# A change to a kernel

A Trainium2 kernel in raw Bass. Each change is traced through the code before it is run; then its result is given, and at the end why.

## The inputs

From the reference program:

~~~python
D_MODEL = 1024
BATCH = 1
SEQ = 256
DEPTH = 1
CHUNK = 64
D_MIX = D_MODEL
CONV_WIDTH = D_MIX // 2
CONV_GROUPS = 8
CONV_K = 3
HGRN_WIDTH = D_MIX - CONV_WIDTH
HGRN_HEADS = 4
HGRN_DK = HGRN_WIDTH // HGRN_HEADS
HGRN_DV = HGRN_WIDTH // HGRN_HEADS
N_PROJ_SLOTS = 7
PROJ_WIDTH = 3 * CONV_WIDTH + 4 * HGRN_WIDTH
MEM_LEN = 256
XATTN_HEADS = 4
XATTN_HEAD_DIM = D_MODEL // XATTN_HEADS
N_GROUPS = 4
EXPERTS_PER_GROUP = 4
N_EXPERTS = N_GROUPS * EXPERTS_PER_GROUP
TOPK_IN_GROUP = 2
D_EXPERT = D_MODEL // 2
EPS = 1e-6
DEPTH_2 = 2
GRID_W = 64
CTX_LEN = 256
HEAD_DIM = 64
ROPE_BASE = 10000.0
NEG_INF = -1e30
Q_BLOCK = 128
NA_HEADS = 8
NA_WIN_R = 8
NA_WIN_C = 16
NA_QCB = 16
NA_KCB = 32
NA_WIDTH = NA_HEADS * HEAD_DIM
NA_SCALE = HEAD_DIM ** -0.5
MLA_HEADS = 8
MLA_Q_LORA = 384
MLA_KV_LORA = 256
MLA_NOPE = 64
MLA_ROPE = 32
MLA_V = 64
MLA_QK = MLA_NOPE + MLA_ROPE
MLA_WIDTH = MLA_HEADS * MLA_V
MLA_SCALE = MLA_QK ** -0.5
DIFF_HEADS = 4
DIFF_D = 64
DIFF_V = 2 * DIFF_D
def setup_inputs(seed=0):
    out = dict(first_inputs(seed))
    for name, value in second_inputs(seed + 1).items():
        if name != "x":
            out[name + "_2"] = value
    return out
def setup_inputs(seed=0):
    import zlib
    import numpy as np
    out = dict(_drawn_inputs(seed))
    spreads = {}
    factors = {'hgrn_norm': 3.447,
     'xattn_norm': 8.0,
     'mem_norm': 8.0,
     'b_group': 8.0,
     'b_expert': 8.0,
     'final_norm': 2.722,
     'norm_g_2': 2.725,
     'na_rpb_2': 8.0,
     'na_q_g_2': 8.0,
     'na_k_g_2': 8.0,
     'mla_cq_g_2': 8.0,
     'mla_ckv_g_2': 7.041,
     'mla_q_g_2': 8.0,
     'mla_k_g_2': 8.0,
     'diff_q_g_2': 8.0,
     'diff_k_g_2': 8.0,
     'diff_lk1_2': 5.16,
     'diff_lq2_2': 8.0,
     'diff_lk2_2': 3.119,
     'diff_subln_g_2': 3.832}
    for name, (base, spread) in spreads.items():
        noise = np.random.default_rng([zlib.crc32(name.encode()), seed]).standard_normal(out[name].shape)
        drawn = base * np.exp(spread * noise) if base else spread * noise
        out[name] = __import__('jax').numpy.asarray(drawn.astype(out[name].dtype))
    for name, factor in factors.items():
        out[name] = (out[name] * factor).astype(out[name].dtype)
    return out
~~~

## The kernel

This version passes the check below. Parts that the changes do not touch are left out, as marked.

~~~python
from contextlib import ExitStack
import math
import concourse.bass as bass
from concourse import mybir
F32 = mybir.dt.float32
F32R = mybir.dt.float32r
U32 = mybir.dt.uint32
ALU = mybir.AluOpType
ACT = mybir.ActivationFunctionType
X_AXIS = mybir.AxisListType.X
P = 128
D = 1024
# ... lines 13 to 17 left out
SLOT = KT_D * 512
RING = 4
# ... lines 20 to 26 left out
LAYERS = 2
UNITS = 8
# ... lines 29 to 33 left out
BRANCHES = ["na", "mla", "diff"]
# ... lines 35 to 62 left out
        self.sem, self.name, self.count, self.book = sem, name, 0, book
    def step(self, *key):
        self.count += 1
        self.book["now"][(self.name, key)] = self.count
        return 1
    def at(self, *key):
        return self.book["before"].get((self.name, key), 1) if self.book["before"] is not None else 1
# ... lines 70 to 72 left out
def weight_chunks(w):
    def cols(ap, c0, n):
        return ap[:, c0:c0 + n].rearrange("(k p) n -> p k n", p=P)
    before, after = [], []
    for part in [4, 3, 5, 6, 1, 2, 0]:
        before.append((("mix", part), cols(w["w_in"][0], 512 * part, 512), ("mix", part, 1)))
    for half in range(2):
        before.append((("mixout", half), cols(w["w_out"][0], 512 * half, 512), ("mixout", half, TT - 1)))
    for n in range(2):
        before.append((("xk", n), cols(w["w_kv"][0], 512 * n, 512), ("xk", n, 1)))
    for n in range(2):
        before.append((("xv", n), cols(w["w_kv"][0], D + 512 * n, 512), ("xv", n, TT - 1)))
    for n in range(2):
        before.append((("xq", n), cols(w["w_q"][0], 512 * n, 512), ("xq", n, 1)))
    for n in range(2):
        before.append((("xo", n), cols(w["w_o"][0], 512 * n, 512), ("xo", n, TT - 1)))
    for l in range(LAYERS):
        win = w["w_in_2"][l]
        def add(key, src, *last):
            after.append((key, src, last))
        def add_split(key, c0, n, *last, of=win):
            src = cols(of, c0, n)
            after.append(((*key, "s0"), src[:, 0:KT_S, :], ("first", *key)))
            after.append(((*key, "s1"), src[:, KT_S:KT_D, :], last))
        def add_conditioning(l, numbers):
            for n in numbers:
                add(("ada", l, n), cols(w["w_ada_2"][l], 512 * n, 512), "ada", l, n)
        if l == 0:
            add_conditioning(l, range(4))
        for b, branch in enumerate(BRANCHES):
            if branch == "mla":
# ... lines 104 to 106 left out
                add(("mla", l, "ukv"), cols(w["w_ukv_2"][l], 0, 1024), "mla", l, "ukv", 3, 1)
                add(("mla", l, "uq"), cols(w["w_uq_2"][l], 0, 768), "mla", l, "uq", 3, 1)
            else:
                for part, c0 in zip("kvq", (C_NAK, C_NAV, C_NAQ) if branch == "na" else (C_DK, C_DV, C_DQ)):
                    add_split((branch, l, part), c0, 512, branch, l, part, 3)
                add_split(("z", l, b), C_Z + 512 * b, 512, "z", l, b, 3)
            if branch == "diff" and l + 1 < LAYERS:
# ... lines 114 to 121 stand in the diff
    return before, after
def tiles_of(l, what):
    return [0, 1, 2, 3] if l < LAYERS - 1 or what == "kv" else [2, 3]
def attention_units(l):
    return [(t, u) for t in tiles_of(l, "q") for u in range(UNITS)]
def load_program(sp, k):
    w = k.w
    before, after = weight_chunks(w)
    def load(n, chunks, ring):
        key, src, _ = chunks[n]
# ... lines 132 to 134 left out
        dst = k.pool6[:, slot * SLOT:slot * SLOT + src.shape[1] * src.shape[2]]
        k.loads[slot] += 1
        k.landed[key] = (slot, 16 * k.loads[slot])
        k.chunk_floats[key] = src.shape[1] * src.shape[2]
        sp.dma_start(dst.rearrange("p (k n) -> p k n", k=src.shape[1]), src).then_inc(k.slot_loaded[slot], 16)
# ... lines 140 to 161 left out
    for slot in range(MOE_RING):
# ... lines 163 to 165 left out
        else:
            sp.wait_ge(k.scores_done.sem, k.scores_done.at("x", TT - 1, HEADS1 - 1))
# ... lines 168 to 201 left out
    def load_bias(l):
        for t in range(TT):
            for r in range(2):
                for h in range(8):
                    at = w["rpb"][l, h, 7 - 2 * t - r, 0:1]
                    src = bass.AP(tensor=at.tensor, offset=at.offset, ap=[[1, 64], [127, 4], [1, 64]])
                    dst = k.bias[64 * r:64 * r + 64, t, h, :].rearrange("p (a b) -> p a b", a=4)
                    sp.dma_start(dst, src).then_inc(k.bias_loaded, 16)
# ... lines 210 to 212 left out
    for n in range(len(after)):
        key = after[n][0]
        if key == ("out", 0, 1, "s0"):
            sp.wait_ge(k.merged.sem, k.merged.at(0, 2, 1, 3))
            load_layer_vectors(1)
            load_bias(1)
# ... lines 219 to 224 stand in the diff
    sp.wait_ge(k.stored, 16)
def tensor_program(pe, k):
    readers = {}
    def wait(signal, *key):
        pe.wait_ge(signal.sem, signal.at(*key))
    def use(bank, signal, *key):
        if bank in readers:
# ... lines 232 to 234 left out
    def weights(key, kt, cols):
        slot, value = k.landed[key]
        pe.wait_ge(k.slot_loaded[slot], value)
        return k.pool6[:, slot * SLOT:slot * SLOT + kt * cols].rearrange("p (k n) -> p k n", k=kt)
    def split_weights(key, cols):
        if key[0] in ("na", "diff") and key[2:] in (("v", "s1"), ("q", "s0"), ("q", "s1")) or key[0] == "z" and key[2] != 1:
# ... lines 241 to 243 left out
        slot, _ = k.landed[key]
        parts = (k.split_ring[:, slot, HALF:HALF + KT_S * cols], k.split_ring[:, slot, 0:KT_S * cols])
# ... lines 246 to 250 left out
    def gemm_split(key, cols, groups, middle=None, between=None, ready=None, lhs=None):
        left_hi, left_lo = lhs or (k.h_hi, k.h_lo)
        banks = {}
        for part in range(2):
            w_hi, w_lo = split_weights((*key, "s%d" % part), cols)
            for step, tile, reader in groups:
# ... lines 257 to 260 left out
                for c in range(KT_S):
                    kt = KT_S * part + c
                    h_hi, h_lo = left_hi[:, kt, P * tile:P * tile + P], left_lo[:, kt, P * tile:P * tile + P]
                    out = banks[tile][:, 0:cols]
# ... lines 265 to 279 left out
    def gemm_rows(key, kt, cols, lhs, groups, out_cols=None):
        wt = weights(key, kt, cols)
        for step, tile, c0, n, reader in groups:
# ... lines 283 to 298 left out
    def transposes(step, blocks, reader, width=P):
        flip[0] += 1
        bank = k.bank_of[step] = use("T%d" % (flip[0] % 2), *reader)
# ... lines 302 to 306 left out
        for half in range(2):
# ... lines 308 to 314 left out
    bank = use("T0", k.cols_ready)
    for n in range(2):
        mm = nc.tensor.transpose(bank[:, P * n:P * n + P], k.col_rows[:, n, :], k.ident)
    mm.then_inc(k.turned.sem, k.turned.step("cols"))
# ... lines 319 to 321 left out
    def level_scores(n):
# ... lines 323 to 327 left out
        if size == 128:
# ... lines 329 to 332 left out
            mm.then_inc(k.scores_done.sem, k.scores_done.step("level", n, 0))
            return
        for half in range(2):
# ... lines 336 to 340 left out
            mm.then_inc(k.scores_done.sem, k.scores_done.step("level", n, half))
# ... lines 342 to 353 left out
        bank = use("O%d" % t, k.hgrn_out, t)
# ... lines 355 to 366 left out
    for half in range(2):
# ... lines 368 to 384 left out
    def cross_scores(n):
        t, h = units[n]
        bank = k.bank_of["x", t, h] = use("S%d" % (n % 2), k.probs_ready, "x", t, h)
# ... lines 388 to 390 left out
        mm.then_inc(k.scores_done.sem, k.scores_done.step("x", t, h))
# ... lines 392 to 396 left out
        bank = k.bank_of["xo_bank", t, h] = use("O%d" % (n % 2), k.cross_out, t, h)
# ... lines 398 to 416 left out
    bank = k.bank_of["router",] = gemm_bank(k.routed)
# ... lines 418 to 423 left out
    bank = k.bank_of["places",] = gemm_bank(k.places_read)
# ... lines 425 to 430 left out
    for bank in sorted(readers):
# ... lines 432 to 453 left out
        for part, bank, sem, freed in ((0, gate_bank, k.pair_gate, k.pair_silu), (1, up_bank, k.pair_up, k.pair_hidden)):
# ... lines 455 to 476 left out
        for half in range(2):
# ... lines 478 to 498 left out
        for part, (sem, freed) in enumerate([(k.moe_gate, k.moe_silu), (k.moe_up, k.moe_hidden)]):
# ... lines 500 to 542 left out
        bank = k.bank_of["ada", l, n] = gemm_bank(k.ada_rows_ready, l, n)
# ... lines 544 to 556 left out
    for l in range(LAYERS):
        for t in range(4):
            turn_normed(("h", l), t)
        def project(branch, part, kind, cols=512):
# ... lines 561 to 570 left out
        def attention(branch):
            dim, vd = QK_DIM[branch], V_DIM[branch]
            todo = attention_units(l)
            def scores(n):
# ... lines 575 to 584 left out
                mm.then_inc(k.scores_done.sem, k.scores_done.step(branch, l, t, u))
# ... lines 586 to 601 left out
            for n in range(len(todo) + 1):
# ... lines 603 to 608 left out
                if branch == "diff" and l + 1 < LAYERS:
# ... lines 610 to 613 left out
        for b, branch in enumerate(BRANCHES):
            def gate_product():
                gemm_split(("z", l, b), 512, [(("z", l, b, t), t, (k.z_read, l, b, t)) for t in tiles_of(l, "q")])
            if branch == "mla":
                project("mla", "ckv", "kv", cols=288)
                project("mla", "cq", "q", cols=384)
                gate_product()
                for part, kind, n in (("ckv", "kv", 2), ("cq", "q", 3)):
                    for t in tiles_of(l, kind):
                        wait(k.latent_normed, l, part, t)
                        src = k.ckv_rows if part == "ckv" else k.cq_rows
                        transposes((part, l, t), [src[:, t, P * c:P * c + P] for c in range(n)], (k.latent_turned, l, part, t))
                wait(k.latent_turned, l, "cq", 3)
                gemm_rows(("mla", l, "ukv"), 2, 1024, lambda c, t: k.ckvt[:, c, P * t:P * t + P],
                          [(("mla", l, "ukv", t, half), t, 512 * half, 512, (k.proj_read, "mla", l, "ukv", t, half))
                           for t in tiles_of(l, "kv") for half in range(2)])
# ... lines 630 to 632 left out
            for t in tiles_of(l, "kv"):
                turn_heads(branch, "k", t)
            if branch == "mla":
                gemm_rows(("mla", l, "uq"), 3, 768, lambda c, t: k.cqt[:, c, P * t:P * t + P],
                          [(("mla", l, "uq", t, half), t, 384 * half, 384, (k.proj_read, "mla", l, "uq", t, half))
                           for t in tiles_of(l, "q") for half in range(2)])
# ... lines 639 to 641 left out
            for t in tiles_of(l, "q"):
# ... lines 643 to 645 left out
            def turn_branch():
                for t in tiles_of(l, "q"):
                    wait(k.branch_gated, l, b, t)
                    transposes(("o", l, b, t), [k.o[:, t, P * c:P * c + P] for c in range(4)], (k.branch_turned, l, b, t))
# ... lines 650 to 659 stand in the diff
                           middle=turn_branch if half == 0 else None, between=branch_product)
        for t in tiles_of(l, "q"):
            for half in range(2):
# ... lines 663 to 672 left out
        for half in range(2):
            gemm_split(("out", l, half), 512,
                       [(("out", l, half, t), t, (k.layer_done, "x", l, t, half)) for t in tiles_of(l, "q")],
                       ready=(lambda t: (k.y_split, l, t, 1)) if half == 0 else None, lhs=(k.y_hi, k.y_lo))
def scalar_program(act, k):
    nc = k.nc
    def wait(signal, *key):
        act.wait_ge(signal.sem, signal.at(*key))
    def activate(out, in_, func, **more):
        return nc.scalar.activation(out, in_, func, **more)
    wait(k.cols_ready)
    for n, name in enumerate(["c_2", "c_ctx_2"]):
        ins = activate(k.sc[:, :, n], k.cols[:, COLS[name]:COLS[name] + 8], ACT.Silu)
    ins.then_inc(k.silu_c.sem, k.silu_c.step())
    wait(k.lb_diff)
    activate(k.lb, k.lb_raw, ACT.Sigmoid).then_inc(k.lb_ready.sem, k.lb_ready.step())
    for pair in range(2):
        wait(k.gemm_done, "mix", 4, pair)
        at = slice(512 * pair, 512 * pair + 512)
        bank = k.bank_of["mix", 4, pair]
        activate(k.lf[:, at], bank, ACT.Sigmoid)
        activate(k.kk[:, at], bank, ACT.Sigmoid, scale=-1.0).then_inc(k.mix_read.sem, k.mix_read.step(4, pair))
    for pair in range(2):
        wait(k.gemm_done, "mix", 3, pair)
        activate(k.qq[:, 512 * pair:512 * pair + 512], k.bank_of["mix", 3, pair], ACT.Copy)\
            .then_inc(k.mix_read.sem, k.mix_read.step(3, pair))
    wait(k.f_ready)
    activate(k.lf, k.lf, ACT.Ln).then_inc(k.logf_ready.sem, k.logf_ready.step())
    for t in range(TT):
        wait(k.gemm_done, "mix", 5, t)
        activate(k.v[:, t, :], k.bank_of["mix", 5, t], ACT.Copy).then_inc(k.mix_read.sem, k.mix_read.step(5, t))
    def level_exp(n):
# ... lines 705 to 707 left out
        activate(k.level_e, k.level_d, ACT.Exp).then_inc(k.level_exp.sem, k.level_exp.step(n))
    for part, dst, func in [(6, k.silu_g, ACT.Silu), (1, k.cc, ACT.Copy)]:
# ... lines 710 to 712 left out
        for pair in range(2):
            wait(k.gemm_done, "mix", part, pair)
            activate(dst[:, 512 * pair:512 * pair + 512], k.bank_of["mix", part, pair], func)\
# ... lines 716 to 736 left out
    def cross_exp(n):
# ... lines 738 to 741 left out
        activate(k.probs[:, n % 2, 0:TOK], k.bank_of["x", t, h][:, 0:TOK], ACT.Exp, bias=k.nmax[:, n % 4:n % 4 + 1],
                 accum_out=k.psums[:, n % 4:n % 4 + 1]).then_inc(k.probs_ready.sem, k.probs_ready.step("x", t, h))
    cross_exp(0)
    for n, (t, h) in enumerate(units):
# ... lines 746 to 750 left out
        activate(k.probs_t[:, n % 2, 0:TOK], k.bank_of["xp", t, h][:, 0:TOK], ACT.Copy)\
            .then_inc(k.probs_turned.sem, k.probs_turned.step("x", t, h))
        wait(k.pv_done, "x", t, h)
        activate(k.t_out[:, 2 * h:2 * h + 2, P * t:P * t + P],
# ... lines 755 to 757 left out
    activate(k.route_ge, k.route_ge, ACT.Exp).then_inc(k.route_exp.sem, k.route_exp.step("group"))
    wait(k.route_diff, "expert")
    activate(k.route_ee, k.route_ee, ACT.Exp).then_inc(k.route_exp.sem, k.route_exp.step("expert"))
    def expert(e, first):
        for pair in range(2):
# ... lines 763 to 765 left out
            activate(k.moe_g[:, pair, :], k.all_banks[pair], ACT.Silu).then_inc(k.moe_silu, 1)
    def weights_out(p):
        act.wait_ge(k.pair_turned, p + 1)
        activate(k.weighted_t, k.all_banks[4][:, 0:TOK], ACT.Copy).then_inc(k.pair_weights, 1)
    def expert_pair(p, first, last):
# ... lines 771 to 773 left out
        activate(k.pair_g, k.all_banks[0], ACT.Silu).then_inc(k.pair_silu, 1)
        act.wait_ge(k.pair_h_turned, p + 1)
        activate(k.pair_ht, k.all_banks[6].rearrange("p (c n) -> p c n", c=4), ACT.Copy).then_inc(k.pair_h_ready, 1)
        act.wait_ge(k.pair_down, p + 1)
        for half in range(2):
            activate(k.down_rows[:, 512 * half:512 * half + 512], k.all_banks[2 + half], ACT.Copy).then_inc(k.pair_rows, 1)
# ... lines 780 to 788 left out
    with act.Else():
        expert(0, True)
        expert(1, False)
        with act.Fori(1, N_EXPERTS // 2) as i:
            for j in range(2):
                expert(2 * i + j, False)
    for l in range(LAYERS):
        wait(k.lam_dots, l)
        activate(k.lam2, k.lam2, ACT.Exp).then_inc(k.lam_exp.sem, k.lam_exp.step(l))
        def conditioning_rows(l, n):
            wait(k.gemm_done, "ada", l, n)
            if n >= 4:
                wait(k.turned, "ada t", min(l + 1, LAYERS - 1), n - 2)
            elif n >= 2:
                wait(k.turned, "ada t", l, n - 2)
            elif l > 0:
                wait(k.turned, "ada t", l - 1, n + 2)
            activate(k.ada_rows[:, n % 2, :], k.bank_of["ada", l, n], ACT.Copy)\
                .then_inc(k.ada_rows_ready.sem, k.ada_rows_ready.step(l, n))
        def high_parts(*keys):
            for key in keys:
                slot, value = k.landed[key]
                act.wait_ge(k.slot_loaded[slot], value)
                n = k.chunk_floats[key]
                activate(k.split_ring[:, slot, HALF:HALF + n], k.pool6[:, slot * SLOT:slot * SLOT + n], ACT.Copy)\
                    .then_inc(k.weights_high.sem, k.weights_high.step(*key))
        halves = lambda *key: [(*key, "s0"), (*key, "s1")]
        next_halves = {"na": [*halves("mla", l, "ckv"), ("mla", l, "cq", "s0")],
                       "mla": [*halves("diff", l, "k"), ("diff", l, "v", "s0")]}
        if l == 0:
            for n in range(4):
                conditioning_rows(l, n)
        high_parts(*halves("na", l, "k"))
        for t in range(4):
            wait(k.ht_ready, ("h", l), t, 1)
            activate(k.h_hi[:, :, P * t:P * t + P], k.h_new[:, t % 2], ACT.Copy)\
                .then_inc(k.h_high.sem, k.h_high.step(l, t))
        high_parts(("na", l, "v", "s0"))
        def middle_high(n, tiles, *keys):
            if n == len(tiles) // 2 - 1:
                high_parts(*keys)
        def project(branch, part, kind, *ahead):
            for n, t in enumerate(tiles_of(l, kind)):
                wait(k.gemm_done, branch, l, part, t)
                bank = k.bank_of[branch, l, part, t]
                if part == "v":
                    dst, src = k.v[:, t, :], bank
                elif part == "ckv":
                    dst, src = k.ckv_rows[:, t, :], bank[:, 0:288]
                elif part == "cq":
                    dst, src = k.cq_rows[:, t, :], bank[:, 0:384]
                else:
                    dst, src = k.head_rows[:, t, 0:512], bank
                    if part == "q" and t in tiles_of(l, "kv"):
                        wait(k.turned, branch, l, "k", t, 1)
                activate(dst, src, ACT.Copy).then_inc(k.proj_read.sem, k.proj_read.step(branch, l, part, t))
                middle_high(n, tiles_of(l, kind), *ahead)
        def gate(b):
            if b > 0:
                wait(k.merged, l, b - 1, 1, 3)
            for t in tiles_of(l, "q"):
                wait(k.gemm_done, "z", l, b, t)
                activate(k.sz[b][:, t, :], k.bank_of["z", l, b, t], ACT.Silu).then_inc(k.z_read.sem, k.z_read.step(l, b, t))
        def turn_heads(branch, part, t):
            dim = QK_DIM[branch]
            dst = k.qt if part == "q" else k.kt
            for g in range(2):
                wait(k.turned, branch, l, part, t, g)
                activate(dst[0:dim, 4 * g:4 * g + 4, P * t:P * t + P],
# ... lines 858 to 860 left out
        for b, branch in enumerate(BRANCHES):
            if branch == "mla":
                project("mla", "ckv", "kv", ("mla", l, "cq", "s1"))
                high_parts(("z", l, b, "s0"))
                project("mla", "cq", "q", ("z", l, b, "s1"))
                gate(b)
                for t in tiles_of(l, "kv"):
                    for half in range(2):
                        wait(k.gemm_done, "mla", l, "ukv", t, half)
                        bank = k.bank_of["mla", l, "ukv", t, half].rearrange("p (h d) -> p h d", h=4)
                        activate(k.head_rows[:, t, 384 * half:384 * half + 384].rearrange("p (h d) -> p h d", h=4)[:, :, 0:64],
                                 bank[:, :, 0:64], ACT.Copy)
                        activate(k.v[:, t, 256 * half:256 * half + 256].rearrange("p (h d) -> p h d", h=4),
                                 bank[:, :, 64:128], ACT.Copy)\
                            .then_inc(k.proj_read.sem, k.proj_read.step("mla", l, "ukv", t, half))
            else:
                project(branch, "k", "kv", (branch, l, "v", "s1"))
                high_parts((branch, l, "q", "s0"))
                project(branch, "v", "kv", (branch, l, "q", "s1"))
            for t in tiles_of(l, "kv"):
                turn_heads(branch, "k", t)
            if branch == "mla":
                for t in tiles_of(l, "q"):
                    for half in range(2):
                        wait(k.gemm_done, "mla", l, "uq", t, half)
                        activate(k.head_rows[:, t, 384 * half:384 * half + 384],
                                 k.bank_of["mla", l, "uq", t, half][:, 0:384], ACT.Copy)\
                            .then_inc(k.proj_read.sem, k.proj_read.step("mla", l, "uq", t, half))
            else:
                high_parts(("z", l, b, "s0"))
                project(branch, "q", "q", ("z", l, b, "s1"))
                gate(b)
            for t in tiles_of(l, "q"):
                turn_heads(branch, "q", t)
            todo = attention_units(l)
            def exp(n):
# ... lines 897 to 901 left out
                activate(k.probs[:, n % 2, 0:keys], k.bank_of[branch, l, t, u][:, 0:keys], ACT.Exp,
                         bias=k.nmax[:, n % 4:n % 4 + 1], accum_out=k.psums[:, n % 4:n % 4 + 1])\
                    .then_inc(k.probs_ready.sem, k.probs_ready.step(branch, l, t, u))
            def turned_probs(n):
                t, u = todo[n]
                keys = 512 if t >= 2 else TOK
                wait(k.turned, "p", branch, l, t, u)
                if n >= 2:
# ... lines 910 to 916 stand in the diff
                    exp(n)
                if n >= 1:
                    turned_probs(n - 1)
# ... lines 920 to 927 stand in the diff
                    .then_inc(k.branch_turned.sem, k.branch_turned.step(l, b, t))
            steps = [(half, t) for half in range(2) for t in tiles_of(l, "q")]
            for n, (half, t) in enumerate(steps):
                wait(k.gemm_done, "gm", l, b, half, t)
                if n >= 2:
                    wait(k.merged, l, b, *steps[n - 2])
# ... lines 934 to 942 stand in the diff
                high_parts(*next_halves[branch][1:])
        for t in tiles_of(l, "q"):
            for half in range(2):
                wait(k.turned, "y", l, t, half)
                activate(k.y_hi[:, 4 * half:4 * half + 4, P * t:P * t + P],
# ... lines 948 to 951 left out
        high_parts(*halves("out", l, 0), *halves("out", l, 1))
def vector_program(dve, k):
    nc = k.nc
    v = nc.vector
    def wait(signal, *key):
        dve.wait_ge(signal.sem, signal.at(*key))
# ... lines 958 to 961 left out
    def rstd(sums, n, *key):
        v.tensor_scalar(sums, sums, 1.0 / n, EPS, ALU.mult, ALU.add).then_inc(k.mean_squares.sem, k.mean_squares.step(*key))
        wait(k.rstd_ready, *key)
    def norm(what, tile, src):
        slot = tile % 2
        if slot in xn_reader:
            wait(k.turned, *xn_reader[slot])
        xn_reader[slot] = (what, tile, 1)
        then(v.tensor_tensor_reduce(out=k.xn[:, slot, :], in0=src, in1=src, scale=1.0, scalar=0.0, op0=ALU.mult,
                                    op1=ALU.add, accum_out=k.ss[:, 0:1]))
        rstd(k.ss[:, 0:1], D, what, tile)
        v.tensor_scalar(k.xn[:, slot, :], src, k.ss[:, 0:1], None, ALU.mult)\
            .then_inc(k.norm_rows.sem, k.norm_rows.step(what, tile))
        wait(k.norm_rows, what, tile)
    def ht_out(what, tile, at, gain, shift=None):
        for half in range(2):
# ... lines 978 to 981 left out
            src = k.bank_of[what, tile, half].rearrange("p (c t) -> p c t", c=4)
            ins = v.tensor_tensor(dst, src, gain[:, 4 * half:4 * half + 4].unsqueeze(2).to_broadcast([P, 4, P]), ALU.mult)
            if shift is not None:
                then(ins)
                ins = v.tensor_tensor(dst, dst, shift[:, 4 * half:4 * half + 4].unsqueeze(2).to_broadcast([P, 4, P]), ALU.add)
            ins.then_inc(k.ht_ready.sem, k.ht_ready.step(what, tile, half))
    def col(name, at, n):
        return k.cols[:, COLS[name] + at:COLS[name] + at + n]
    def group_norm(x3, groups, dim, scratch, *key):
        sq = scratch[:, 0:groups * dim].rearrange("p (g d) -> p g d", g=groups)
        then(v.tensor_tensor(sq, x3, x3, ALU.mult))
        then(v.tensor_reduce(k.ss[:, 0:groups], sq, X_AXIS, ALU.add))
# ... lines 994 to 999 left out
    wait(k.turned, "cols")
    v.tensor_copy(k.cols, k.banks["T0"][:, 0:2 * P]).then_inc(k.cols_ready.sem, k.cols_ready.step())
# ... lines 1002 to 1021 left out
        at = slice(TOK * h, TOK * h + TOK)
# ... lines 1023 to 1026 left out
        at = slice(P * n, P * n + P)
# ... lines 1028 to 1042 left out
    def take_scores(n):
        size = (LEVELS + [0])[n]
        if size == P:
            wait(k.scores_done, "level", n, 0)
# ... lines 1047 to 1049 left out
        for half in range(2):
            wait(k.scores_done, "level", n, half)
            dst = k.near_scores[:, 512 * half:512 * half + 512].rearrange("p (b t) -> p b t", b=4)
            src = k.banks["S%d" % half].rearrange("p (b t) -> p b t", b=4)
            v.copy_predicated(dst, mask.bitcast(U32), src).then_inc(k.scores_taken.sem, k.scores_taken.step(n, half))
# ... lines 1055 to 1102 left out
        for half in range(2):
# ... lines 1104 to 1116 left out
    def cross_max(n):
        t, h = units[n]
        wait(k.scores_done, "x", t, h)
# ... lines 1120 to 1152 left out
    v.tensor_tensor(lg, k.bank_of["router",][:, 0:40].rearrange("p (t n) -> p t n", t=TT),
                    k.router_b.unsqueeze(1).to_broadcast([P, TT, 20]), ALU.add).then_inc(k.routed.sem, k.routed.step())
# ... lines 1155 to 1222 left out
    def expert_pair(p, first, last):
# ... lines 1224 to 1230 left out
        for g in range(4):
# ... lines 1232 to 1236 left out
            v.tensor_tensor(at, at, k.all_banks[6 + g % 2], ALU.add).then_inc(k.pair_summed, 1)
    def expert(e, first):
# ... lines 1239 to 1245 left out
        for t in range(TT):
            for half in range(2):
# ... lines 1248 to 1252 left out
                v.scalar_tensor_tensor(out=at, in0=k.all_banks[4 + g], scalar=k.combine[:, t, bass.ds(e, 1)], in1=at,
                                       op0=ALU.mult, op1=ALU.add).then_inc(k.moe_added, 1)
# ... lines 1255 to 1272 left out
    for t in range(TT):
        xt = k.x_rows[:, t, :]
        then(v.tensor_tensor_reduce(out=k.xn[:, t, :], in0=xt, in1=xt, scale=1.0, scalar=0.0, op0=ALU.mult, op1=ALU.add,
# ... lines 1276 to 1279 left out
    all_rows = lambda t: k.ctx_rows[:, t, :] if t < 2 else k.x_rows[:, t - 2, :]
    def take_conditioning(l, n):
# ... lines 1282 to 1284 left out
        v.tensor_reduce(dst, groups, X_AXIS, ALU.add).then_inc(k.ada_taken.sem, k.ada_taken.step(l, n))
    def finish_conditioning(l):
        wait(k.ada_taken, l, 3)
        for who in range(2):
            then(v.tensor_tensor(k.shift[:, who, :], k.shift[:, who, :], col("b_ada_2", 24 * l, 8), ALU.add))
            then(v.tensor_tensor(k.gain[:, who, :], k.gain[:, who, :], col("b_ada_2", 24 * l + 8, 8), ALU.add))
            then(v.tensor_scalar(k.gain[:, who, :], k.gain[:, who, :], 1.0, None, ALU.add))
# ... lines 1292 to 1295 left out
    for l in range(LAYERS):
# ... lines 1297 to 1300 left out
        for n in range(2):
            then(v.tensor_tensor_reduce(out=k.lam_products, in0=row("diff_lq%d_2" % (n + 1)), in1=row("diff_lk%d_2" % (n + 1)),
                                        scale=1.0, scalar=0.0, op0=ALU.mult, op1=ALU.add, accum_out=k.lam2[:, n:n + 1]))
        lam_init = 0.8 - 0.6 * math.exp(-0.3 * l)
        v.tensor_scalar(row("diff_subln_g_2"), row("diff_subln_g_2"), 1.0 - lam_init, None, ALU.mult)\
            .then_inc(k.lam_dots.sem, k.lam_dots.step(l))
        wait(k.lam_exp, l)
        then(v.tensor_tensor(k.neg_lam, k.lam2[:, 1:2], k.lam2[:, 0:1], ALU.subtract))
        then(v.tensor_scalar(k.neg_lam, k.neg_lam, -lam_init, None, ALU.add))
        if l == 0:
            for n in range(4):
                take_conditioning(l, n)
# ... lines 1313 to 1319 stand in the diff
        ht_out(("h", l), 3, P * 3, k.gain[:, 0, :], k.shift[:, 0, :])
        def head_norm(branch, part, t):
            dim = QK_DIM[branch]
            if branch == "mla":
# ... lines 1324 to 1334 left out
        def low_parts(*keys):
            for key in keys:
                slot, _ = k.landed[key]
                n = k.chunk_floats[key]
                wait(k.weights_high, *key)
                v.tensor_tensor(k.split_ring[:, slot, 0:n], k.pool6[:, slot * SLOT:slot * SLOT + n],
                                k.split_ring[:, slot, HALF:HALF + n].bitcast(F32), ALU.subtract)\
                    .then_inc(k.weights_split_dve.sem, k.weights_split_dve.step(*key))
        for branch in BRANCHES:
            b = BRANCHES.index(branch)
            if branch == "mla":
                for part, kind, n, rows, dst, name in (("ckv", "kv", 256, k.ckv_rows, k.ckvt, "mla_ckv_g_2"),
                                                       ("cq", "q", 384, k.cq_rows, k.cqt, "mla_cq_g_2")):
                    for t in tiles_of(l, kind):
                        wait(k.proj_read, "mla", l, part, t)
                        xt = rows[:, t, 0:n]
                        then(v.tensor_tensor_reduce(out=k.xn[:, 0, 0:n], in0=xt, in1=xt, scale=1.0, scalar=0.0,
                                                    op0=ALU.mult, op1=ALU.add, accum_out=k.ss[:, 0:1]))
# ... lines 1353 to 1356 left out
                for part, kind, n, rows, dst, name in (("ckv", "kv", 2, k.ckv_rows, k.ckvt, "mla_ckv_g_2"),
                                                       ("cq", "q", 3, k.cq_rows, k.cqt, "mla_cq_g_2")):
                    for t in tiles_of(l, kind):
# ... lines 1360 to 1364 left out
            for n, t in enumerate(tiles_of(l, "kv")):
                head_norm(branch, "k", t)
                if branch != "mla" and n == 1:
                    low_parts((branch, l, "v", "s1"))
            if branch != "mla":
                low_parts((branch, l, "q", "s0"), (branch, l, "q", "s1"), ("z", l, b, "s0"))
            for n, t in enumerate(tiles_of(l, "q")):
                head_norm(branch, "q", t)
                if branch != "mla" and n == 0:
                    low_parts(("z", l, b, "s1"))
            todo = attention_units(l)
            vd = V_DIM[branch]
            def unit_max(n):
# ... lines 1378 to 1380 left out
                wait(k.scores_done, branch, l, t, u)
                v.tensor_reduce(k.nmax[:, n % 4:n % 4 + 1], bank[:, 0:keys], X_AXIS, ALU.max, negate=True)\
                    .then_inc(k.max_ready.sem, k.max_ready.step(branch, l, t, u))
            def unit_out(n):
# ... lines 1385 to 1390 left out
                if branch == "diff":
                    at = k.o[:, t, vd * (u // 2):vd * (u // 2) + vd]
                    if u % 2:
                        then(v.tensor_tensor(rs, rs, k.neg_lam, ALU.mult))
                        ins = v.scalar_tensor_tensor(out=at, in0=bank, scalar=rs, in1=at, op0=ALU.mult, op1=ALU.add)
# ... lines 1396 to 1401 left out
            for n in range(len(todo) + 2):
# ... lines 1403 to 1406 left out
                if branch == "diff" and l + 1 < LAYERS and n - 2 in CONDITIONING_AT:
                    take_conditioning(l + 1, CONDITIONING_AT.index(n - 2))
            if branch == "diff" and l + 1 < LAYERS:
                finish_conditioning(l + 1)
            for t in tiles_of(l, "q"):
# ... lines 1412 to 1418 left out
            for n, (half, t) in enumerate([(half, t) for half in range(2) for t in tiles_of(l, "q")]):
                at = k.y[:, t, 512 * half:512 * half + 512]
                wait(k.gm_read, l, b, half, t)
                wait(k.gemm_done, "br", l, b, half, t)
                bank = k.bank_of["br", l, b, half, t]
                if b == 0:
                    ins = v.tensor_tensor(at, bank, k.sg[:, n % 2, :], ALU.mult)
                else:
                    then(v.tensor_tensor(k.sg[:, n % 2, :], bank, k.sg[:, n % 2, :], ALU.mult))
                    ins = v.tensor_tensor(at, at, k.sg[:, n % 2, :], ALU.add)
                ins.then_inc(k.merged.sem, k.merged.step(l, b, half, t))
        for t in tiles_of(l, "q"):
# ... lines 1431 to 1436 left out
        for n in (4, 5):
            for who in (["ctx", "x"] if l == 0 else ["x"]):
                wait(k.gemm_done, "gate", l, n, who)
                at = k.gates[:, 0 if who == "x" else 1, 512 * (n - 4):512 * (n - 4) + 512]
                v.tensor_tensor(at, at, k.bank_of["gate", l, n, who], ALU.add)\
                    .then_inc(k.gate_ready.sem, k.gate_ready.step(l, n, who))
        wait(k.gate_ready, l, 5, "x")
        for half in range(2):
            for t in tiles_of(l, "q"):
                wait(k.gemm_done, "out", l, half, t)
                wait(k.turned, "y", l, t, half)
                tmp = k.y[:, t, 512 * half:512 * half + 512]
                at = all_rows(t)[:, 512 * half:512 * half + 512]
# ... lines 1450 to 1455 stand in the diff
    g = nc.gpsimd
    def wait(signal, *key):
        pool.wait_ge(signal.sem, signal.at(*key))
# ... lines 1459 to 1471 left out
    for n, size in enumerate(LEVELS):
        wait(k.level_exp, n)
        if n >= 2:
            wait(k.scores_done, "level", n - 2, 0 if n == 2 else 1)
        half = lambda ap, side: ap.rearrange("p (b two s) -> p b two s", two=2, s=size)[:, :, side, :]
# ... lines 1477 to 1483 left out
    for l in range(LAYERS):
        def low_parts(*keys):
            for key in keys:
                slot, _ = k.landed[key]
                n = k.chunk_floats[key]
                wait(k.weights_high, *key)
                g.tensor_tensor(k.split_ring[:, slot, 0:n], k.pool6[:, slot * SLOT:slot * SLOT + n],
                                k.split_ring[:, slot, HALF:HALF + n].bitcast(F32), ALU.subtract)\
                    .then_inc(k.weights_split.sem, k.weights_split.step(*key))
# ... lines 1493 to 1496 left out
        halves = lambda *key: [(*key, "s0"), (*key, "s1")]
        low_parts(("na", l, "k", "s0"))
        for t in range(3):
            power(1, ("h", l), t)
        low_parts(("na", l, "k", "s1"))
# ... lines 1502 to 1505 left out
        low_parts(("na", l, "v", "s0"))
        pool.wait_ge(k.bias_loaded, 16 * 32 * (l + 1))
        mask = k.colmask.unsqueeze(1).to_broadcast([P, 32, 64])
        for t in range(TT):
            rows = k.bias[:, t, :, :].rearrange("p h (a b) -> p (h a) b", b=64)
            ins = g.tensor_tensor(rows, rows, mask, ALU.add)
        ins.then_inc(k.bias_ready.sem, k.bias_ready.step(l))
        pool.wait_ge(k.rowv_loaded, 16 * (l + 1))
        def finish_heads(branch, part, t):
# ... lines 1515 to 1520 left out
            if branch != "na" and t >= 2:
# ... lines 1522 to 1531 left out
                ins = g.tensor_tensor(x2, tmp[:, 2], tmp[:, 3], ALU.add)
            ins.then_inc(k.heads_ready.sem, k.heads_ready.step(branch, l, part, t))
            wait(k.heads_ready, branch, l, part, t)
        for b, branch in enumerate(BRANCHES):
            if branch == "mla":
                low_parts(("mla", l, "cq", "s1"), ("z", l, b, "s0"))
                for part, kind in (("ckv", "kv"), ("cq", "q")):
                    for t in tiles_of(l, kind):
                        power(1, "latent", l, part, t)
                    if part == "ckv":
                        low_parts(("z", l, b, "s1"))
            for t in tiles_of(l, "kv"):
# ... lines 1544 to 1554 stand in the diff
                low_parts(*halves("diff", l, "k"), ("diff", l, "v", "s0"))
        low_parts(*halves("out", l, 0), *halves("out", l, 1))
def build_program(nc, w, book):
    with ExitStack() as stack:
        def sb(name, cols):
            return stack.enter_context(nc.sbuf_tensor(name, [P, cols], F32))[:, :]
        def sem(name):
            return stack.enter_context(nc.semaphore(name))
# ... lines 1563 to 1573 left out
        qt, kt = k.pool6[:, RING * SLOT:(RING + 1) * SLOT], k.pool6[:, (RING + 1) * SLOT:]
# ... lines 1575 to 1591 left out
        k.cols = sb("cols", 2 * P)
# ... lines 1593 to 1598 left out
        k.lam2, k.neg_lam = small[:, 34:36], small[:, 36:37]
# ... lines 1600 to 1604 left out
        k.lam_products, k.minus_half = small[:, 192:256], small[:, 256:264]
        k.selected, k.places, k.longest = split(small[:, 264:296], 2), small[:, 296:328], small[:, 328:329]
        constant = lambda name: k.const[:, CONST[name][0]:sum(CONST[name])]
        k.ident, k.reverse, k.colmask, k.rank = (constant(name) for name in ("ident", "reverse", "colmask", "rank"))
# ... lines 1609 to 1614 stand in the diff
        k.cq_rows, k.ckv_rows = split(k.v_flat[:, 0:1536], 4), split(o_flat[:, 0:1152], 4)
        k.probs, k.probs_t = split(pp[:, 0:1024], 2), split(pp[:, 1024:2048], 2)
        k.xn = split(pp, 2)
        k.rope_tmp = pp[:, 1024:2048]
        k.bias = aux.rearrange("p (t h n) -> p t h n", t=TT, h=8)
        k.ogt, k.sg = split(aux[:, 0:2048], 4), split(aux[:, 3072:4096], 2)
        k.sz = [split(y_flat[:, 0:2048], 4), split(aux[:, 2048:4096], 4), split(aux[:, 2048:4096], 4)]
        k.cqt, k.ckvt = split(aux[:, 0:1536], 3), split(qt[:, 0:1024], 2)
        k.gates = split(k.v_flat, 2)
        k.ada_rows = split(head[:, 0:1024], 2)
        k.qq, k.kk, k.b, k.lf = (qt[:, 1024 * n:1024 * n + 1024] for n in range(4))
# ... lines 1626 to 1633 left out
        k.cross_q, k.cross_k, k.cross_v = split(qt[:, 0:2048], 8), split(kt[:, 0:2048], 8), split(y_flat[:, 0:2048], 2)
# ... lines 1635 to 1646 left out
        k.mem_loaded = sem("mem_loaded")
        k.router_loaded = sem("router_loaded")
        k.ctx_loaded = sem("ctx_loaded")
# ... lines 1650 to 1655 stand in the diff
        k.moe_gate = sem("moe_gate")
        k.moe_silu = sem("moe_silu")
        k.moe_up = sem("moe_up")
# ... lines 1659 to 1678 left out
        k.scores_done = signal("scores_done")
# ... lines 1680 to 1693 left out
        k.lam_exp = signal("lam_exp")
# ... lines 1695 to 1721 left out
        k.lam_dots = signal("lam_dots")
# ... lines 1723 to 1733 left out
        k.layer_done = signal("layer_done")
# ... lines 1735 to 1742 left out
        with nc.Block() as block:
            @block.sync
            def _(sp):
                load_program(sp, k)
            @block.tensor
            def _(pe):
                tensor_program(pe, k)
            @block.scalar
            def _(act):
                scalar_program(act, k)
            @block.vector
            def _(dve):
                vector_program(dve, k)
            @block.gpsimd
            def _(pool):
# ... lines 1758 to 1765 left out
        at, n = CONST[name]
# ... lines 1767 to 1772 left out
    key = np.arange(grid_w)
# ... lines 1774 to 1800 left out
    for name, at in COLS.items():
# ... lines 1802 to 1821 left out
~~~

## The check

Each version is built for the chip and then run in the instruction-level simulator with its race detector on. The run must end, and the outputs must be finite and agree with the reference within bounds. A version can fail by a data race, a semaphore race, a deadlock, NaN or inf, wrong values, a read of memory that it has not written, or a refusal by the build. The simulator fills memory that was never written with NaN and refuses most reads of bytes that still belong to an earlier tile.

## Change 1, to the kernel above

~~~diff
--- before.py
+++ after.py
@@ -114,8 +114,6 @@
                 add_conditioning(l + 1, range(4))
             for half in range(2):
                 add_split(("gm", l, b, half), C_GM + 1024 * b + 512 * half, 512, "gm", l, b, half, 3)
-                add(("br", l, b, half), cols(w["w_br_2"][l, b], 512 * half, 512), "br", l, b, half, 3)
-                after[-2], after[-1] = after[-1], after[-2]
         add_conditioning(l, range(4, 6))
         for half in range(2):
             add_split(("out", l, half), 512 * half, 512, "out", l, half, 3, of=w["w_out_2"][l])
@@ -219,6 +217,12 @@
         if key[0] == "ada" and key[2] == 4:
             sp.wait_ge(k.pv_done.sem, k.pv_done.at("diff", key[1], 3, UNITS - 1))
             load_gate_bias(key[1])
+        if key[0] == "gm" and key[3:] == (1, "s1"):
+            _, l, b = key[:3]
+            sp.wait_ge(k.scores_done.sem, k.scores_done.at(BRANCHES[b], l, 3, UNITS - 1))
+            for half in range(2):
+                src = w["w_br_2"][l, b][:, 512 * half:512 * half + 512].rearrange("(k p) n -> p k n", p=P)
+                sp.dma_start(k.branch_w[:, half], src).then_inc(k.branch_w_loaded[half], 16)
         load(n, after, RING2)
     sp.wait_ge(k.layer_done.sem, k.layer_done.at("x", LAYERS - 1, 3, 1))
     sp.dma_start(w["out"][0].rearrange("(t p) d -> p t d", p=P), k.x_rows).then_inc(k.stored, 16)
@@ -650,10 +654,10 @@
                 wait(k.branch_turned, l, b, 3)
             for half in range(2):
                 def branch_product(t):
-                    wbr = weights(("br", l, b, half), 4, 512)
+                    pe.wait_ge(k.branch_w_loaded[half], 16 * (len(BRANCHES) * l + b + 1))
                     bank = k.bank_of["br", l, b, half, t] = use("S%d" % (t % 2), k.merged, l, b, half, t)
                     for c in range(4):
-                        mm = nc.tensor.matmul(bank, k.ogt[:, c, P * t:P * t + P], wbr[:, c, :], start=(c == 0), stop=(c == 3))
+                        mm = nc.tensor.matmul(bank, k.ogt[:, c, P * t:P * t + P], k.branch_w[:, half, c, :], start=(c == 0), stop=(c == 3))
                     mm.then_inc(k.gemm_done.sem, k.gemm_done.step("br", l, b, half, t))
                 gemm_split(("gm", l, b, half), 512,
                            [(("gm", l, b, half, t), t, (k.gm_read, l, b, half, t)) for t in tiles_of(l, "q")],
@@ -910,7 +914,7 @@
                     wait(k.pv_done, branch, l, *todo[n - 2])
                 activate(k.probs_t[:, n % 2, 0:keys], k.bank_of["p", branch, l, t, u][:, 0:keys], ACT.Copy)\
                     .then_inc(k.probs_turned.sem, k.probs_turned.step(branch, l, t, u))
-            ahead = halves("gm", l, b, 0)
+            ahead = [*halves("gm", l, b, 0), ("gm", l, b, 1, "s0")]
             last_unit = len(todo) - 1
             for n in range(len(todo) + 1):
                 if n < len(todo):
@@ -920,8 +924,8 @@
                 if branch == "diff" and l + 1 < LAYERS:
                     if n in CONDITIONING_AT:
                         conditioning_rows(l + 1, CONDITIONING_AT.index(n))
-                if n in (last_unit - 3, last_unit):
-                    high_parts(ahead[n == last_unit])
+                if n in (last_unit - 4, last_unit - 2, last_unit):
+                    high_parts(ahead[(n - last_unit + 4) // 2])
             for t in tiles_of(l, "q"):
                 wait(k.turned, "o", l, b, t)
                 activate(k.ogt[:, :, P * t:P * t + P], k.bank_of["o", l, b, t].rearrange("p (c t) -> p c t", c=4), ACT.Copy)\
@@ -934,9 +938,7 @@
                 activate(k.sg[:, n % 2, :], k.bank_of["gm", l, b, half, t], ACT.Sigmoid)\
                     .then_inc(k.gm_read.sem, k.gm_read.step(l, b, half, t))
                 if half == 0:
-                    middle_high(n, tiles_of(l, "q"), ("gm", l, b, 1, "s0"))
-                    if n == len(tiles_of(l, "q")) - 1:
-                        high_parts(("gm", l, b, 1, "s1"))
+                    middle_high(n, tiles_of(l, "q"), ("gm", l, b, 1, "s1"))
                 elif branch != "diff":
                     middle_high(n - len(tiles_of(l, "q")), tiles_of(l, "q"), next_halves[branch][0])
             if branch != "diff":
@@ -1313,7 +1315,8 @@
             finish_conditioning(l)
         wait(k.ada_ready, l)
         for t in range(4):
-            norm(("h", l), t, all_rows(t))
+            if l == 0 or t >= 2:
+                norm(("h", l), t, all_rows(t))
             if t >= 1:
                 who = 1 if t - 1 < 2 else 0
                 ht_out(("h", l), t - 1, P * (t - 1), k.gain[:, who, :], k.shift[:, who, :])
@@ -1450,6 +1453,9 @@
                 then(v.tensor_tensor(tmp, k.bank_of["out", l, half, t],
                                      k.gates[:, 0 if t >= 2 else 1, 512 * half:512 * half + 512], ALU.mult))
                 v.tensor_tensor(at, at, tmp, ALU.add).then_inc(k.layer_done.sem, k.layer_done.step("x", l, t, half))
+                if l + 1 < LAYERS and half == 1 and t < 2:
+                    wait(k.layer_done, "x", l, t, half)
+                    norm(("h", l + 1), t, all_rows(t))
         wait(k.layer_done, "x", l, 3, 1)
 def gpsimd_program(pool, k):
     nc = k.nc
@@ -1544,11 +1550,11 @@
                 finish_heads(branch, "k", t)
             for t in tiles_of(l, "q"):
                 finish_heads(branch, "q", t)
-            low_parts(*halves("gm", l, b, 0))
+            low_parts(*halves("gm", l, b, 0), ("gm", l, b, 1, "s0"))
             if branch == "diff":
                 for t in tiles_of(l, "q"):
                     power(4, "o", l, t)
-            low_parts(*halves("gm", l, b, 1))
+            low_parts(("gm", l, b, 1, "s1"))
             if branch == "na":
                 low_parts(*halves("mla", l, "ckv"), ("mla", l, "cq", "s0"))
             elif branch == "mla":
@@ -1609,6 +1615,7 @@
         k.before, k.iota, k.pick_x, k.pick_ctx = (constant(name) for name in ("before", "iota", "pick_x", "pick_ctx"))
         k.cos_diff, k.sin_diff, k.cos_mla, k.sin_mla = (constant(name) for name in ("cos_diff", "sin_diff", "cos_mla", "sin_mla"))
         k.qt, k.kt = split(qt, 8), split(kt, 8)
+        k.branch_w = qt.rearrange("p (h k n) -> p h k n", h=2, k=4)
         k.v, k.o, k.y = split(k.v_flat, 4), split(o_flat, 4), split(y_flat, 4)
         k.head_rows = split(head, 4)
         k.h_new = y_flat[:, 0:2048].rearrange("p (t c n) -> p t c n", t=2, c=KT_D)
@@ -1650,6 +1657,7 @@
         k.rowv_loaded = sem("rowv_loaded")
         k.bias_loaded = sem("bias_loaded")
         k.gate_bias_loaded = sem("gate_bias_loaded")
+        k.branch_w_loaded = [sem("branch_w_loaded%d" % half) for half in range(2)]
         k.final_norm_loaded = sem("final_norm_loaded")
         k.stored = sem("stored")
         k.slot_loaded = [sem("slot_loaded%d" % n) for n in range(MOE_RING)]
~~~

### Trace

1. Hunks in order.
 - `weight_chunks`: the two `("br", l, b, half)` chunks leave the ring list.
 - `load_program`: before chunk `("gm", l, b, 1, "s1")`, SP waits for the branch's last score, then issues two DMAs into `k.branch_w`, incrementing `branch_w_loaded[0]` and `[1]` by 16.
 - `tensor_program`: `branch_product` waits for `16 * (3*l + b + 1)` and reads `k.branch_w[:, half, c, :]`.
 - `scalar_program`: `ahead` gets three keys, at units last-4, last-2 and last. `("gm", l, b, 1, "s1")` moves to the middle of half 0.
 - `vector_program`: for layer 1, `norm` of tiles 0 and 1 moves from the layer's start into layer 0's `out` loop. It touches `k.xn`, `k.ss`, `mean_squares`, `rstd_ready`, `norm_rows`.
 - `gpsimd_program`: `("gm", l, b, 1, "s0")` joins the first `low_parts`.
 - `build_program`: `k.branch_w` is a view of `qt`, plus two semaphores.

2. Shape of `k.branch_w`. `qt` is one slot, `SLOT = KT_D * 512`, with KT_D = 1024/128 = 8, so 4096 floats. The view h=2, k=4, n=512 is 4096 floats. The source has 512 rows, viewed as 128 partitions by 4 by 512, matching `k.branch_w[:, half]`. Dim 0 of the SBUF side is the partition and the last dim is contiguous. As a matmul operand it is fp32 SBUF, N = 512, one PSUM bank, the same kind of memory as the old pool6 weights. Legal.

3. Does the load overwrite `qt` while scores still read it? PE issues scores in unit order. The last unit is (3, 7) in both layers, because `tiles_of(1, "q")` is [2, 3]. SP waits for `scores_done` at `(BRANCHES[b], l, 3, UNITS - 1)`, the key that PE steps. The Trainium skill's TensorE page states that MATMULs complete in program order, so this increment covers all earlier score reads. ACT's writes of `qt` precede those scores. That side is ordered.

4. Who writes `qt` after `branch_w` is read? For mla, `k.ckvt = split(qt[:, 0:1024], 2)` is filled by DVE, after DVE has run `wait(k.gemm_done, "br", l, b, half, t)` through half 1, tile 3. For q heads, ACT waits for `turned` of transposes that PE issues after the last branch product. Both of these follow the reads.

5. Semaphore counts. Layer 0 gives 16, 32, 48 on each half's semaphore; layer 1 gives 64, 80, 96. Each half has its own semaphore. The next branch's load needs that branch's last score, which PE issues after this branch's waits and products. So no two loads in flight share a semaphore, and every wait is for the full count.

6. Can the SP wait block a chunk that attention needs? Before the wait SP has issued z s0/s1, the conditioning chunks (for diff in layer 0), gm half 0 s0/s1 and gm half 1 s0. On PE, attention uses only conditioning chunks from that tail. The slot-release lines are left out; on printed signals the earlier chunks are consumed by PE before or during attention. ACT's new third `high_parts` at last_unit asks for `("gm", l, b, 1, "s0")`, which precedes the SP wait. The index gives (0, 2, 4)//2 = 0, 1, 2, within the three entries. `("gm", l, b, 1, "s1")` is wanted by ACT in half 0, after all scores. No cycle appears there.

7. Order of split halves. ACT copies gm 0 s0, 0 s1, 1 s0, then 1 s1; Pool's `low_parts` subtracts in the same order. For diff, Pool does 1 s0 before `power(4, "o", l, t)`, and ACT supplies its high part at last_unit, without needing the normed output. That closes.

8. The moved norms. First run: layer 0, half = 1, t = 0. DVE steps `layer_done`, waits for it, and calls `norm(("h", 1), 0, all_rows(0))`. Rows 0 are final there, since half 0 was added earlier on the same queue. At layer 1 the loop skips t = 0, 1, and the `ht_out` keys still match.

9. Are `k.xn` bytes free? `k.xn` shares `pp` with `probs`, `probs_t` and `rope_tmp`; attention's readers finished before the branch outputs that DVE already consumed. `xn_reader` also guards each slot. Whether a left-out alias uses `pp` in the output stage cannot be seen.

10. Who answers `rstd` in the moved norm? It steps `mean_squares`, then runs `wait(k.rstd_ready, *key)` with key `(("h", 1), 0)`. The printed partner is Pool's `power(1, ("h", l), t)`, in the loop `for t in range(3)`. The diff does not move it. Pool reaches it only in its iteration l = 1, after `low_parts(("na", l, "k", "s0"))`, which runs `wait(k.weights_high, *key)` for `("na", 1, "k", "s0")`.

11. Who steps `weights_high` for `("na", 1, "k", "s0")`? ACT, in `high_parts(*halves("na", l, "k"))` at l = 1. Layer 0's ACT program ends with `high_parts(*halves("out", l, 0), *halves("out", l, 1))`; `next_halves` names only mla and diff chunks, so nothing does it early. At l = 1, ACT's first line is `wait(k.lam_dots, l)`.

12. Who steps `lam_dots` for l = 1? DVE, in `.then_inc(k.lam_dots.sem, k.lam_dots.step(l))` at the start of its own iteration l = 1. That stands after layer 0's whole `out` loop, which now contains the norm. The count needed is 2; only layer 0's increment has happened.

13. The ring of waits is therefore:
 - DVE in the layer 0 `out` loop waits for `rstd_ready (("h", 1), 0)`.
 - Pool waits for `weights_high ("na", 1, "k", "s0")` before its power.
 - ACT waits for `lam_dots` of layer 1 before that high copy.
 - DVE steps `lam_dots` only after the norm.
 Before the change the norm followed `lam_dots` and `lam_exp` on DVE, so ACT could go on to the high copy.

14. Could another line break it? Each engine's stream is in program order and a wait holds what follows. The first-pass value 1 from `at` is only for the pass without a book; `before` supplies the real counts afterwards. Even if SP has loaded na k, ACT cannot pass its wait. Left-out lines 1493-1496 come before the `low_parts` call in Pool's loop, but the matching power for this key is the printed one.

15. Ranking. The `branch_w` alias, its semaphores and the gm reordering close on printed lines. The cycle of step 13 uses three unconditional waits, is independent of timing, and is met at the first moved norm. No earlier data race is visible. The forecast is a run that stops with DVE, Pool and ACT each waiting at the turn from layer 0 to layer 1.

Verdict before the run: it deadlocks (chance of passing: 3 in 100).

### Result

The version deadlocked.

~~~text
DeadlockException: Deadlock detected!
simulate(): machine quiescent with 30 timeline(s) still parked — deadlock:
  core 0 I-12460: parked on SemWait { wait: SyncWait { sync_type: semaphore, id: 202, ant_name: Some("rstd_ready"), wait_mode: sem_ge_imm, wait_value: Some(53), wait_reg: None }, receive_overhead_ns: 7 }
  core 0 I-13612: parked on SemWait { wait: SyncWait { sync_type: semaphore, id: 145, ant_name: Some("weights_high"), wait_mode: sem_ge_imm, wait_value: Some(39), wait_reg: None }, receive_overhead_ns: 35 }
[cut]
~~~

## Trying a fix

Steps 10 to 13 found this. The cut message parks one wait at `rstd_ready` 53 and another at `weights_high` 39; layer 0 makes 38 high parts, so 39 is `("na", 1, "k", "s0")`. The two moved norms need their Pool powers moved to layer 0's end as well.

~~~diff
--- before.py
+++ after.py
@@ -1503,5 +1503,5 @@
         halves = lambda *key: [(*key, "s0"), (*key, "s1")]
         low_parts(("na", l, "k", "s0"))
-        for t in range(3):
+        for t in range(0 if l == 0 else 2, 3):
             power(1, ("h", l), t)
         low_parts(("na", l, "k", "s1"))
@@ -1561,4 +1561,7 @@
                 low_parts(*halves("diff", l, "k"), ("diff", l, "v", "s0"))
         low_parts(*halves("out", l, 0), *halves("out", l, 1))
+        if l + 1 < LAYERS:
+            for t in range(2):
+                power(1, ("h", l + 1), t)
 def build_program(nc, w, book):
     with ExitStack() as stack:
~~~

Pool now answers both moved norms before it asks for a layer 1 weight. The `out` splits ahead of them are needed by the product that DVE has already awaited, so no new cycle closes. Each key is stepped once and in DVE's order. The risk left is a hidden fault: an unseen alias of `pp` or `qt`, or a ring slot. That weighs less than the closed cycle. Chance of passing: 84 in 100.

The patched version passed the check.

The run confirms that the cycle is gone and that the simulator reports no second fault; the patched version was not run on a chip. The patch cures the fault. It gives up nothing of the change, nor any overlap: ACT's copy for layer 1's first `low_parts` waits for `lam_dots`, which DVE steps after both moved norms. "Each key is stepped once" rests partly on the left-out body of `power` and the left-out lines 1502-1505.

## Why change 1 failed

The rule comes from the code: an engine's wait holds everything behind it in its stream, so a request can move earlier only if no wait ahead of its answer needs, directly or through other engines, a signal that the requester gives after the request. Here such a wait stands ahead of both answers, so the patch moved them too. Before the change, DVE stepped `lam_dots` ahead of all four norms of the layer, and that order protected these lines. The Trainium skill's page on debugging hangs lists unsatisfiable semaphore waits as a cause of hangs, so a chip would hang too (not run).

The trace in hindsight. The forecast was right. Steps 10 to 12 decided it, and step 13 closes the ring.

Steps 3, 6 and 9 rest partly on left-out lines: the body that issues scores, the slot-release waits, and aliases of `pp`. The deadlock alone does not settle these. The patched version keeps the `branch_w` alias, the new gm order and the moved norms, and it passed the check, so the doubts of those steps brought no reported fault in the simulator. The trace named no second fault.

To carry over. When a step that needs answers from other engines moves earlier in its engine's stream, follow each answering engine's stream from its previous work to the answer, and check that no wait on the way needs, directly or through another engine, a signal that the moved step now precedes.
